# A change to a kernel

A Trainium2 kernel in raw Bass. Each change is traced through the code before it is run; then its result is given, and at the end why.

## The inputs

From the reference program:

~~~python
D_MODEL = 1024
BATCH = 1
SEQ = 512
DEPTH = 2
N_META = 16
GRID_W = 64
N_HEADS = 8
N_KV_HEADS = 2
HEAD_DIM = 128
GQA_GROUP = N_HEADS // N_KV_HEADS
ATTN_WIDTH = N_HEADS * HEAD_DIM
KV_WIDTH = N_KV_HEADS * HEAD_DIM
ROT_HALF = HEAD_DIM // 2
ROPE_THETA = 10000.0
Q_BLOCK = 128
F_GROUPS = 4
F_GROUP_DIM = 128
F_WIDTH = F_GROUPS * F_GROUP_DIM
N_BRANCH = 2
IN_WIDTH = 2 * F_WIDTH + 2 * ATTN_WIDTH + 2 * KV_WIDTH + N_BRANCH * D_MODEL
EPS = 1e-6
kernel_name = "hybrid_fnet_axialgqa_gated_encoder"
_drawn_inputs = setup_inputs
def setup_inputs(seed: int = 0) -> dict:
    key = jax.random.key(seed)
    ks = jax.random.split(key, 12)
    f32 = jnp.float32
    x = jax.random.normal(ks[0], (BATCH, SEQ, D_MODEL), f32)
    meta_tokens = jax.random.normal(ks[1], (N_META, D_MODEL), f32)
    norm_g = 1.0 + 0.02 * jax.random.normal(ks[2], (DEPTH, D_MODEL), f32)
    w_in = jax.random.normal(ks[3], (DEPTH, D_MODEL, IN_WIDTH), f32) * D_MODEL ** -0.5
    b_gate = 0.02 * jax.random.normal(ks[4], (DEPTH, N_BRANCH * D_MODEL), f32)
    q_norm_g = 1.0 + 0.02 * jax.random.normal(ks[5], (DEPTH, HEAD_DIM), f32)
    k_norm_g = 1.0 + 0.02 * jax.random.normal(ks[6], (DEPTH, HEAD_DIM), f32)
    w_fmix = jax.random.normal(ks[7], (DEPTH, F_GROUPS, F_GROUP_DIM, F_GROUP_DIM), f32) * F_GROUP_DIM ** -0.5
    w_fproj = jax.random.normal(ks[8], (DEPTH, F_WIDTH, D_MODEL), f32) * F_WIDTH ** -0.5
    w_aproj = jax.random.normal(ks[9], (DEPTH, ATTN_WIDTH, D_MODEL), f32) * ATTN_WIDTH ** -0.5
    w_out = jax.random.normal(ks[10], (DEPTH, D_MODEL, D_MODEL), f32) * D_MODEL ** -0.5
    return {"x": x, "meta_tokens": meta_tokens, "norm_g": norm_g, "w_in": w_in, "b_gate": b_gate,
            "q_norm_g": q_norm_g, "k_norm_g": k_norm_g, "w_fmix": w_fmix, "w_fproj": w_fproj,
            "w_aproj": w_aproj, "w_out": w_out}
def setup_inputs(seed=0):
    import zlib
    import numpy as np
    out = dict(_drawn_inputs(seed))
    spreads = {}
    factors = {'norm_g': 5.81, 'b_gate': 8.0, 'q_norm_g': 8.0, 'k_norm_g': 8.0}
    for name, (base, spread) in spreads.items():
        noise = np.random.default_rng([zlib.crc32(name.encode()), seed]).standard_normal(out[name].shape)
        drawn = base * np.exp(spread * noise) if base else spread * noise
        out[name] = __import__('jax').numpy.asarray(drawn.astype(out[name].dtype))
    for name, factor in factors.items():
        out[name] = (out[name] * factor).astype(out[name].dtype)
    return out
~~~

## The kernel

This version passes the check below. Parts that the changes do not touch are left out, as marked.

~~~python
from contextlib import ExitStack
import numpy as np
import concourse.bass as bass
from concourse import mybir
F32, F32R = mybir.dt.float32, mybir.dt.float32r
ALU, ACT, AX = mybir.AluOpType, mybir.ActivationFunctionType, mybir.AxisListType
P = 128
D, SEQ, DEPTH, META = 1024, 512, 2, 16
S = SEQ + META
NC = D // P
HALF = S // 2
HEADS, KV, GQA, HD = 8, 2, 4, 128
FG = 4
# ... lines 14 to 24 left out
C_FVAL, C_FGATE, C_Q, C_K, C_V = 0, 512, 1024, 2048, 2304
C_AGATE, C_GF, C_GA = 2560, 3584, 4608
T_K0, T_K1, T_Q0, T_V0, T_V1 = range(5)
T_HEAD = 5
T_FG0 = T_HEAD + 14
T_FOUR = T_HEAD + 16
# ... lines 31 to 37 stand in the diff
U_A = U_CW + 1
UL = U_A + FG
W_RMS, W_K0, W_K1 = range(3)
W_HEAD = 3
W_M0 = W_HEAD + 4 * HEADS
W_F = W_M0 + KV
# ... lines 44 to 46 left out
O_M0 = O_HEAD + 2 * HEADS
O_SW = O_M0 + 2 * KV
O_B = O_SW + 1
OL = O_B + FG
QT_M0 = 4 * HEADS
QTL = QT_M0 + KV
ROPES = 10
R_H, R_K0, R_K1, R_Q0 = range(4)
R_QM = R_Q0 + HEADS
RL = R_QM + 1
Q_COL, M_COL = 8, 12
NORMS = 3
A_M0 = HEADS
ATT = A_M0 + KV
H_FG, H_MIX, HL = HEADS, HEADS + FG, HEADS + FG + 2 * NC
def program(nc, x, meta, norm_g, w_in, b_gate, q_g, k_g, w_fmix, w_fproj, w_aproj, w_out,
            eye, rope, dft_pos, dft_ch, out):
    with ExitStack() as ctx:
# ... lines 65 to 79 left out
        rot = sb("rot", [P, 4, S])
# ... lines 81 to 122 left out
        ropes = [[slot(n) for n in (2, 3, 5, 6)], [fgate[:, n, :] for n in range(4)]]
        v_t = slot(7, 2).rearrange("p (a b) -> p a b", a=2)
# ... lines 125 to 136 left out
        turn = ps("turn", [P, 512])
# ... lines 138 to 152 left out
        turn_full, turn_free = sem("turn_full"), sem("turn_free")
        score_full, score_free = sem("score_full"), sem("score_free")
        mixed_full, mixed_free = sem("mixed_full"), sem("mixed_free")
        rs_ready = sem("rs_ready")
        diag_ready = sem("diag_ready")
        rot_loaded, rot_ready = sem("rot_loaded"), sem("rot_ready")
        swapped = [sem("swapped0"), sem("swapped1")]
        rsq_ready = sem("rsq_ready")
        rope_parts = sem("rope_parts")
        rope_ready = sem("rope_ready")
        rope_hi = sem("rope_hi")
        rope_done = sem("rope_done")
# ... lines 165 to 194 left out
        def slot_of(T, odd):
            return T % 2 if odd is None else odd
        @block.sync
        def _(sp):
# ... lines 199 to 204 left out
            def load(l, T, w, col, odd=None, rows=D, of=None):
                of = l if of is None else of
                s = slot_of(T, odd)
                wait_apart(sp, w_ready, l * TL + T + 1)
                sp.dma_start(w_raw[:, s, 0:rows // P, :],
                             w[of, :, bass.ds(col, P)].rearrange("(k p) f -> p k f", p=P)
                             ).then_inc(raw_landed[s], 16)
            def swap(l, T, unit, rp=0):
                raw, partner = ropes[rp][0], ropes[rp][1]
                wait_apart(sp, tile_taken, l * TL + T + 3)
                if not rp:
                    wait_apart(sp, rope_ready, l * ROPES + unit + 1)
                for q in range(4):
                    a, b = q * QUARTER, (q ^ 1) * QUARTER
                    sp.dma_start(partner[a:a + QUARTER, :], raw[b:b + QUARTER, :]).then_inc(swapped[rp], 16)
            load(0, T_K0, w_in, C_K)
            load(0, T_K1, w_in, C_K + P)
            with sp.Fori(0, DEPTH) as l:
                load(l, T_Q0, w_in, C_Q)
                wait_apart(sp, rope_done, l * ROPES + 1)
                sp.dma_start(rot[:, 0:2, :], rope).then_inc(rot_loaded, 16)
                sp.dma_start(rot[:, 2:4, :], rope).then_inc(rot_loaded, 16)
                load(l, T_V0, w_in, C_V)
                load(l, T_V1, w_in, C_V + P)
                swap(l, T_K0, 0)
                swap(l, T_K1, 1, 1)
                load(l, T_HEAD, w_in, C_Q + P)
# ... lines 232 to 249 stand in the diff
                wait_apart(sp, silu_ready, l * HEADS + HEADS)
# ... lines 251 to 256 stand in the diff
                load(l, T_FOUR + 6, w_in, C_FVAL + 3 * P)
                with sp.Fori(0, NC) as j:
                    load(l, T_MIX + 4 * j, w_in, C_GF + P * j, odd=0)
                    load(l, T_MIX + 1 + 4 * j, w_in, C_GA + P * j, odd=1)
                    load(l, T_MIX + 2 + 4 * j, w_aproj, P * j, odd=0)
                    load(l, T_MIX + 3 + 4 * j, w_fproj, P * j, odd=1, rows=FG * P)
                with sp.Fori(0, NC // 2) as j:
                    load(l, T_OUT + 2 * j, w_out, 2 * P * j, odd=0)
                    load(l, T_OUT + 1 + 2 * j, w_out, P + 2 * P * j, odd=1)
                load(l, TL, w_in, C_K, of=DEPTH - 1 - l)
                load(l, TL + 1, w_in, C_K + P, of=DEPTH - 1 - l)
# ... lines 268 to 273 left out
        def _(pe):
            def passes(dst, whi, wlo, mhi, mlo, first, last, done=None):
                for n, (w, m) in enumerate(((wlo, mhi), (whi, mlo), (whi, mhi))):
                    for b in range(len(dst)):
                        i = pe.matmul(dst[b], w, m[b], start=first and n == 0, stop=last and n == 2)
                if done is not None:
# ... lines 280 to 282 left out
            def tile(l, T, k0=0, k1=NC, odd=None, hi=x_hi, lo=x_lo, chunks=NC, ahead=None):
                s = slot_of(T, odd)
                if k0 == 0:
                    pe.wait_ge(w_ready, l * TL + T + 3)
                    pe.wait_ge(tile_taken, l * TL + T + 1)
                for k in range(k0, min(k1, chunks)):
                    if ahead is not None:
                        ahead(k)
                    passes([acc[:, s, 0, 0:HALF], acc[:, s, 1, 0:HALF]], w_hi[:, s, k, :], w_lo[:, s, k, :],
                           cols(hi[:, k, :]), cols(lo[:, k, :]), k == 0, k == chunks - 1,
                           tile_done if k == chunks - 1 else None)
            def sum_squares(l, use, src):
                pe.wait_ge(turn_free, l * UL + use + 1)
# ... lines 296 to 298 left out
                i.then_inc(turn_full, 1)
            def broadcast(l, n, use):
# ... lines 301 to 303 left out
                    c = NT * (t % 3)
                    i = pe.matmul(score[:, t // 3, c:c + NT], ones[0:NT, :],
                                  diag[0:NT, NT * t:NT * (t + 1)], start=True, stop=True)
                i.then_inc(score_full, 1)
            def turn_values(l, kv):
                pe.wait_ge(tile_taken, l * TL + T_V0 + kv + 3)
                pe.wait_ge(turn_free, l * UL + U_V0 + kv + 1)
                pe.wait_ge(mixed_free, l * OL + O_V0 + kv + 1)
                for c in range(4):
                    i = pe.transpose(turn[:, c * P:(c + 1) * P], v_t[:, kv, c * P:(c + 1) * P], ident[:])
                i.then_inc(turn_full, 1)
                pe.transpose(mixed[0:META, 0:P], v_t[:, kv, TAIL:S], ident[:]).then_inc(mixed_full, 1)
            def q_norm(l, use, unit):
                pe.wait_ge(rsq_ready, l * ROPES + unit + 2)
                pe.wait_ge(turn_free, l * UL + use + 1)
                for t in range(ROW_TILES):
                    i = pe.matmul(turn[:, t:t + 1], rp_sq[:, META + P * t:META + P * (t + 1)], ones[:, 0:1],
                                  start=True, stop=True)
                i.then_inc(turn_full, 1)
# ... lines 323 to 326 left out
            def turn_probs(l, q, use, s, n, tail_at, tail_last):
                pe.wait_ge(turn_free, l * UL + use + 1)
# ... lines 329 to 334 left out
                i.then_inc(turn_full, 1)
            def weigh_values(l, use, last_use, kv, n):
                pe.wait_ge(turn_free, l * UL + last_use + 2)
# ... lines 338 to 344 left out
            def query(l, w, t, kv):
                a = META + P * t
                scores(l, w + t, q_hi[:, a:a + P], q_lo[:, a:a + P], kv, P)
            def turned(l, q, u, o, t):
# ... lines 349 to 379 stand in the diff
                       kv, 4 * META)
            def turned_meta(l, kv):
                pe.wait_ge(mixed_free, l * OL + O_M0 + 2 * kv + 1)
                turn_probs(l, QT_M0 + kv, U_M0 + kv, kv, 4 * META, 0, True)
# ... lines 384 to 392 left out
            def positions(l, g):
                pe.wait_ge(score_free, l * WL + W_F + g + 2)
                pe.wait_ge(ft_ready, l + 1)
                for part, (bank, free, full, use) in enumerate(((turn, turn_free, turn_full, l * UL + U_A),
# ... lines 397 to 417 left out
            with pe.Fori(0, DEPTH) as l:
# ... lines 419 to 422 left out
                sum_squares(l, U_RMS, sqsum)
# ... lines 424 to 427 left out
                pe.wait_ge(rsq_ready, l * ROPES + 2)
                sum_squares(l, U_K0, rp_sq)
                tile(l, T_Q0, 4, NC)
                pe.wait_ge(rsq_ready, l * ROPES + 3)
                sum_squares(l, U_K1, silu)
# ... lines 433 to 468 stand in the diff
                with pe.Fori(1, FG - 1) as g:
                    tile(l, T_FOUR + 2 * g, 0, 3, odd=1)
                    positions(l, g - 1)
                    tile(l, T_FOUR + 2 * g, 3, NC, odd=1)
                    tile(l, T_FOUR + 1 + 2 * g, odd=0)
                    channels(l, g)
                tile(l, T_FOUR + 6, 0, 3)
                positions(l, FG - 2)
                tile(l, T_FOUR + 6, 3, NC)
# ... lines 478 to 488 left out
                with pe.Fori(1, NC) as j:
# ... lines 490 to 492 left out
                with pe.Fori(0, NC // 2) as j:
# ... lines 494 to 506 left out
        def _(act):
            def split_hi(l, T, odd=None, n=NC):
                s = slot_of(T, odd)
                act.wait_ge(raw_landed[s], 8 * TL * l + 8 * (T - s) + 16)
                act.wait_ge(tile_done, l * TL + T + 1)
                act.activation(w_hi[:, s, 0:n, :], w_raw[:, s, 0:n, :], ACT.Copy).then_inc(w_hi_ready, 1)
# ... lines 513 to 517 left out
            def square(l, T, norm_use, rp=0):
                act.wait_ge(tile_taken, l * TL + T + 3)
                act.wait_ge(turn_full, l * UL + norm_use + 1)
                act.activation(silu if rp else rp_sq, ropes[rp][0], ACT.Square).then_inc(rsq_ready, 1)
            def q_square(l, T, norm_use, h):
                act.wait_ge(tile_taken, l * TL + T + 3)
                act.activation(qm_sq[:, h, :], ropes[0][0][:, 0:META], ACT.Square)
                square(l, T, norm_use)
            def k_hi_part(l, kv):
                act.wait_ge(score_free, l * WL + W_K0 + kv + 2)
                act.activation(k_hi[:, kv, :], ropes[kv][3], ACT.Copy).then_inc(rope_hi, 1)
            def q_hi_part(l, h, unit):
                act.wait_ge(rope_ready, l * ROPES + unit + 2)
                act.activation(qm_hi[:, h, :], ropes[0][2][:, 0:META], ACT.Copy)
                act.activation(q_hi, ropes[0][2], ACT.Copy).then_inc(rope_hi, 1)
            def value_hi(l, kv):
                act.wait_ge(turn_full, l * UL + U_V0 + kv + 1)
                act.wait_ge(mixed_full, l * OL + O_V0 + kv + 1)
                act.activation(v_hi[0:META, kv, 4, :], mixed[0:META, 0:P], ACT.Copy)
                act.activation(v_hi[:, kv, 0:4, :], turn[:, :].rearrange("p (c d) -> p c d", c=4),
                               ACT.Copy).then_inc(v_hi_ready, 1)
            def exps(l, q, s, n, col, slot_use):
                act.wait_ge(bias_ready, l * QTL + q + 1)
                act.wait_ge(turn_full, l * UL + slot_use + 1)
                act.activation(halves(prob[0:n, s, :]), score[0:n, :, 0:HALF], ACT.Exp, bias=nbias[0:n, s:s + 1],
                               scale=rs[0:n, col:col + 1], accum_out=rsum[0:n, s:s + 1]).then_inc(score_free, 1)
            def probs_hi(l, use, n, at, o):
                act.wait_ge(turn_full, l * UL + use + 1)
# ... lines 546 to 548 left out
            def tail_hi_part(l, o, n):
                act.wait_ge(mixed_full, l * OL + o + 1)
                act.activation(tail_hi[0:META, 0:n], mixed[0:META, 0:n], ACT.Copy).then_inc(tail_hi_ready, 1)
# ... lines 552 to 554 left out
            def att_hi_part(l, n, o):
                act.wait_ge(mixed_free, l * OL + o + 2)
                if isinstance(n, int) and n >= A_M0:
# ... lines 558 to 562 left out
            def meta_exps(l, kv):
                exps(l, QT_M0 + kv, kv, 4 * META, M_COL + kv, U_M0 - 3 + kv)
            def meta_probs_hi(l, kv):
                probs_hi(l, U_M0 + kv, 4 * META, 0, O_M0 + 2 * kv)
# ... lines 567 to 591 stand in the diff
                act.wait_ge(score_full, l * WL + W_F + g)
                act.activation(xf_hi, fold, ACT.Copy).then_inc(fold_hi_ready, 1)
            def channels_hi_part(l, g):
# ... lines 595 to 610 left out
            def mix(l, j):
                T = T_MIX + 4 * j
                split_hi(l, T + 4, odd=0)
                split_hi(l, T + 5, odd=1)
# ... lines 615 to 623 left out
            for c in range(NC):
                absorb(c, c, c % 2)
                if c < 2:
                    split_hi(0, T_K0 + c)
            with act.Fori(0, DEPTH) as l:
                split_hi(l, T_Q0)
                square(l, T_K0, U_RMS)
                split_hi(l, T_V0)
                square(l, T_K1, U_RMS, 1)
                split_hi(l, T_V1)
                q_square(l, T_Q0, U_K0, 0)
# ... lines 635 to 654 stand in the diff
                               ACT.Copy).then_inc(ft_hi_ready, 1)
# ... lines 656 to 662 stand in the diff
                split_hi(l, T_FOUR + 3)
                gate_tanh(l, T_FOUR + 1, fgate[:, 1, :])
                channels_hi_part(l, 0)
                with act.Fori(1, FG - 1) as g:
                    sines(l, g - 1)
                    z_hi_part(l, g - 1)
                    split_hi(l, T_FOUR + 2 + 2 * g, odd=1)
                    fold_hi_part(l, g)
                    split_hi(l, T_FOUR + 3 + 2 * g, odd=0)
                    gate_tanh(l, T_FOUR + 1 + 2 * g, fgate[:, g + 1, :])
# ... lines 673 to 675 left out
                split_hi(l, T_MIX + 1)
                fold_hi_part(l, FG - 1)
                split_hi(l, T_MIX + 2)
# ... lines 679 to 682 left out
                split_hi(l, T_MIX + 3, n=FG)
                gate_of_mix(l, 0, 1)
                mix(l, 0)
                with act.Fori(1, NC) as j:
                    split_hi(l, T_MIX + 2 + 4 * j, odd=0)
                    gate_of_mix(l, j, 0)
                    split_hi(l, T_MIX + 3 + 4 * j, odd=1, n=FG)
                    gate_of_mix(l, j, 1)
                    mix(l, j)
                with act.Fori(0, NC // 2) as j:
                    for b in range(2):
                        split_hi(l, T_OUT + 2 + 2 * j + b, odd=b)
# ... lines 695 to 699 left out
        def _(dve):
            def split_lo(l, T, odd=None, n=NC):
                s = slot_of(T, odd)
                dve.wait_ge(w_hi_ready, l * TL + T + 1)
                dve.tensor_tensor(w_lo[:, s, 0:n, :], w_raw[:, s, 0:n, :], w_hi[:, s, 0:n, :].bitcast(F32),
                                  ALU.subtract).then_inc(w_ready, 1)
            def result(s):
                return acc[:, s, :, 0:HALF]
            def take(l, T, dst, odd=None):
                dve.wait_ge(tile_done, l * TL + T + 3)
                dve.tensor_tensor(halves(dst), result(slot_of(T, odd)), halves(rstd[:]), ALU.mult).then_inc(tile_taken, 1)
            def take_rope(l, T, unit, odd=None, rp=0):
                if not rp:
                    dve.wait_ge(rsq_ready, l * ROPES + unit + 1)
                    dve.wait_ge(rope_ready, l * ROPES + unit + 1)
                take(l, T, ropes[rp][0], odd)
            def absorb(n, gain_l, c, s):
                dve.wait_ge(x_ready, n + 1)
                dve.tensor_scalar(xg[:, s, :], h_t[:, c, :], ngain[:, gain_l, bass.ds(c, 1)], None,
                                  ALU.mult).then_inc(xg_ready, 1)
            def mean_squares(l, use, r, rows, at, n, scale, eps):
                dve.wait_ge(turn_full, l * UL + use + 1)
                dve.wait_ge(rs_ready, l * RL + r + 1)
                dve.tensor_scalar(ms[0:rows, at:at + n], turn[0:rows, 0:n], scale, eps, ALU.mult, ALU.add
                                  ).then_inc(turn_free, 1)
            def diagonals(l, r, n):
                dve.wait_ge(rs_ready, l * RL + r + 2)
                for t in range(NP_):
# ... lines 728 to 744 stand in the diff
                dve.tensor_tensor(halves(ropes[kv][3]), score[:, :, 0:HALF], halves(ropes[kv][2]), ALU.mult
                                  ).then_inc(score_free, 1)
            def value_lo(l, kv):
                dve.wait_ge(v_hi_ready, l * KV + kv + 1)
                dve.tensor_tensor(v_lo[0:META, kv, 4, :], mixed[0:META, 0:P], v_hi[0:META, kv, 4, :].bitcast(F32),
                                  ALU.subtract).then_inc(mixed_free, 1)
                dve.tensor_tensor(v_lo[:, kv, 0:4, :], turn[:, :].rearrange("p (c d) -> p c d", c=4),
                                  v_hi[:, kv, 0:4, :].bitcast(F32), ALU.subtract).then_inc(turn_free, 1)
            def maximum(l, w, q, s, n, col, r):
                dve.wait_ge(score_full, l * WL + w + 1)
                dve.tensor_reduce(rmax[0:n, s:s + 1], score[0:n, :, 0:HALF], AX.XY, ALU.max).then_inc(max_ready, 1)
                dve.wait_ge(max_ready, l * QTL + q + 1)
                dve.wait_ge(rs_ready, l * RL + r + 2)
                dve.tensor_scalar(nbias[0:n, s:s + 1], rmax[0:n, s:s + 1], rs[0:n, col:col + 1], -1.0,
                                  ALU.mult, ALU.mult).then_inc(bias_ready, 1)
            def inverse(l, w, s, n):
                dve.wait_ge(score_free, l * WL + w + 2)
                dve.reciprocal(rinv[0:n, s:s + 1], rsum[0:n, s:s + 1]).then_inc(rinv_ready, 1)
            def probs_lo(l, q, n, at):
                dve.wait_ge(pt_hi_ready, l * QTL + q + 1)
                dve.tensor_tensor(pt_lo[:, :, at:at + n], turn[:, 0:4 * n].rearrange("p (c q) -> p c q", c=4),
                                  pt_hi[:, :, at:at + n].bitcast(F32), ALU.subtract).then_inc(turn_free, 1)
            def tail_lo_part(l, n_tail, n):
                dve.wait_ge(tail_hi_ready, l * ATT + n_tail + 1)
                dve.tensor_tensor(tail_lo[0:META, 0:n], mixed[0:META, 0:n], tail_hi[0:META, 0:n].bitcast(F32),
                                  ALU.subtract).then_inc(mixed_free, 1)
            def silus(l, T, h):
                dve.wait_ge(tanh_ready, l * HL + h + 1)
                dve.wait_ge(tile_taken, l * TL + T + 3)
                dve.scalar_tensor_tensor(agm[:, h, :], ag_th[:, 0:META], 1.0, ag_raw[:, 0:META], ALU.add, ALU.mult)
                dve.scalar_tensor_tensor(silu, ag_th, 1.0, ag_raw, ALU.add, ALU.mult).then_inc(silu_ready, 1)
            def output(l, n, o, dst, src, gate):
                dve.wait_ge(mixed_full, l * OL + o + 1)
                dve.wait_ge(att_done, l * ATT + n + 1)
                dve.scalar_tensor_tensor(dst, src, 0.5, gate, ALU.mult, ALU.mult).then_inc(mixed_free, 1)
# ... lines 780 to 813 stand in the diff
                probs_lo(l, QT_M0 + kv, 4 * META, 0)
                tail_lo_part(l, A_M0 + kv, 4 * META)
            def meta_output(l, kv):
                output(l, A_M0 + kv, O_M0 + 2 * kv + 1, att[:, 0:4 * META], mixed[:, 0:4 * META],
                       flat(agm[:, 4 * kv:4 * kv + 4, :]))
            def fourier_gate(l, T, g):
                dve.wait_ge(tanh_ready, l * HL + H_FG + g + 1)
                dve.wait_ge(tile_taken, l * TL + T + 3)
                dve.scalar_tensor_tensor(fgate[:, g, :], ag_th, 1.0, fgate[:, g, :], ALU.add, ALU.mult
                                         ).then_inc(fgate_ready, 1)
# ... lines 824 to 826 left out
            def fold_group(l, g, T):
                take(l, T, fv, odd=1)
# ... lines 829 to 831 left out
                dve.tensor_tensor(fold[:, 0, 1:FOLD], fv[:, 1:FOLD], fv[:, S - 1:FOLD:-1], ALU.add)
# ... lines 833 to 839 left out
            def unfold(l, g):
                dve.wait_ge(turn_full, l * UL + U_A + g + 1)
# ... lines 842 to 844 left out
                dve.tensor_tensor(fz[:, S - 1:FOLD:-1], turn[:, 1:FOLD], fb[:, 1:FOLD], ALU.add).then_inc(turn_free, 1)
                dve.wait_ge(turn_free, l * UL + U_A + g + 2)
                dve.wait_ge(fgate_ready, l * FG + g + 1)
                dve.scalar_tensor_tensor(fz, fz, 0.5, fgate[:, g, :], ALU.mult, ALU.mult).then_inc(z_gated, 1)
            def gated(l, j, b):
                T = T_MIX + 4 * j
# ... lines 851 to 854 left out
                dve.scalar_tensor_tensor(halves(y), halves(g), 1.0, result(b), ALU.add, ALU.mult
                                         ).then_inc(tile_taken, 1)
                split_lo(l, T + 4 + b, odd=b)
            for s, n in ((w_ready, 2), (tile_taken, 2), (turn_free, 1), (score_free, 1), (mixed_free, 1)):
# ... lines 859 to 862 left out
            def init_sums(c):
# ... lines 864 to 866 left out
                else:
                    dve.wait_ge(hsq_added, c + 2)
                    dve.tensor_tensor(sqsum[:], sqsum[:], hsq[:, c % 2, :], ALU.add).then_inc(hsq_added, 1)
            dve.wait_ge(gain_in, 16)
            for c in range(NC):
# ... lines 872 to 879 left out
                if c == 3:
                    split_lo(0, T_K0)
            init_sums(NC - 1)
            split_lo(0, T_K1)
            dve.wait_ge(param_in, 16 * PARAMS)
            dve.wait_ge(bias_in, 16)
            dve.tensor_scalar(bhalf[:], bhalf[:], 0.5, None, ALU.mult).then_inc(const_ready, 1)
            with dve.Fori(0, DEPTH) as l:
                mean_squares(l, U_RMS, R_H, NT, 0, NP_, 1.0 / D, EPS)
                diagonals(l, R_H, 0)
                split_lo(l, T_Q0)
# ... lines 891 to 895 left out
                for n in range(4):
                    i = dve.tensor_scalar(rot[:, n, :], rot[:, n, :], gains[:, l, n:n + 1], None, ALU.mult)
                i.then_inc(rot_ready, 1)
                take_rope(l, T_K1, 1, rp=1)
                split_lo(l, T_V0)
                dve.wait_ge(rot_ready, l + 1)
                rotate(l, 0, 2, T_K0, split=0)
                mean_squares(l, U_K0, R_K0, NT, 0, NP_, 1.0 / HD, EPS)
                rotate(l, 1, 2, T_K1, rp=1)
                diagonals(l, R_K0, 1)
                take_rope(l, T_Q0, 2)
                split_lo(l, T_V1)
                mean_squares(l, U_K1, R_K1, NT, 0, NP_, 1.0 / HD, EPS)
                scale_k(l, 0)
# ... lines 910 to 938 stand in the diff
                         ft_hi[0:FT], ft_ready)
                take(l, T_FOUR + 1, fgate[:, 1, :])
                split_lo(l, T_FOUR + 3)
                channels_lo_part(l, 0)
                fourier_gate(l, T_FOUR + 1, 1)
                with dve.Fori(1, FG - 1) as g:
                    unfold(l, g - 1)
                    fold_group(l, g, T_FOUR + 2 * g)
                    split_lo(l, T_FOUR + 2 + 2 * g, odd=1)
                    take(l, T_FOUR + 1 + 2 * g, fgate[:, g + 1, :], odd=0)
                    split_lo(l, T_FOUR + 3 + 2 * g, odd=0)
                    channels_lo_part(l, g)
                    fourier_gate(l, T_FOUR + 1 + 2 * g, g + 1)
                unfold(l, FG - 2)
                fold_group(l, FG - 1, T_FOUR + 6)
                split_lo(l, T_MIX + 1)
                take(l, T_MIX, gf)
                split_lo(l, T_MIX + 2)
                channels_lo_part(l, FG - 1)
                unfold(l, FG - 1)
                take(l, T_MIX + 1, ga)
                split_lo(l, T_MIX + 3, n=FG)
                for b in range(2):
                    gated(l, 0, b)
                with dve.Fori(1, NC) as j:
                    T = T_MIX + 4 * j
                    dve.wait_ge(tile_taken, l * TL + T + 2)
                    take(l, T, gf, odd=0)
                    split_lo(l, T + 2, odd=0)
                    take(l, T + 1, ga, odd=1)
                    split_lo(l, T + 3, odd=1, n=FG)
                    for b in range(2):
                        gated(l, j, b)
                with dve.Fori(0, NC // 2) as j:
                    for b in range(2):
                        T, c = T_OUT + 2 * j + b, 2 * j + b
                        dve.wait_ge(tile_done, l * TL + T + 3)
                        dve.scalar_tensor_tensor(halves(h_t[:, c, :]), result(b), 0.5, halves(h_t[:, c, :]),
                                                 ALU.mult, ALU.add).then_inc(tile_taken, 1)
                        dve.wait_ge(tile_taken, l * TL + T + 3)
                        absorb(l * NC + NC + c, l + 1, c, b)
                        split_lo(l, T + 2, odd=b)
# ... lines 981 to 984 left out
        def _(pool):
# ... lines 986 to 990 left out
            def absorb(n, c, s, first):
                x_lo_part(n, c, s)
                wait_apart(pool, hsq_ready, n + 1)
                if first:
                    pool.tensor_copy(sqsum[:], hsq[:, s, :]).then_inc(hsq_added, 1)
                else:
                    pool.wait_ge(hsq_added, n + 2)
                    pool.tensor_tensor(sqsum[:], sqsum[:], hsq[:, s, :], ALU.add).then_inc(hsq_added, 1)
            def power(l, use, rows, at, n, exps_at=None):
                pool.wait_ge(turn_free, l * UL + use + 2)
                if exps_at is not None:
# ... lines 1002 to 1004 left out
            def k_lo_part(l, kv, n):
                pool.wait_ge(rope_hi, l * ROPES + n + 1)
                minus(k_lo[:, kv, :], ropes[kv][3], k_hi[:, kv, :], rope_done)
            def q_lo_part(l, h, n):
                pool.wait_ge(rope_hi, l * ROPES + n + 1)
                src = ropes[0][2]
                pool.tensor_tensor(qm_lo[:, h, :], src[:, 0:META], qm_hi[:, h, :].bitcast(F32), ALU.subtract)
                minus(q_lo, src, q_hi, rope_done)
            def normalise(l, q, s, n):
                wait_apart(pool, rinv_ready, l * QTL + q + 1)
                pool.tensor_scalar(prob[0:n, s, :], prob[0:n, s, :], rinv[0:n, s:s + 1], 1.0, ALU.mult,
                                   ALU.mult).then_inc(prob_ready, 1)
            def att_lo_part(l, n):
                pool.wait_ge(att_hi_ready, l * ATT + n + 1)
                if isinstance(n, int) and n >= A_M0:
                    c, src = slice(4 * (n - A_M0), 4 * (n - A_M0) + 4), att[:, 0:4 * META]
                    minus(att_lo[:, c, 0:META], src.rearrange("p (a b) -> p a b", a=4), att_hi[:, c, 0:META], att_done)
# ... lines 1022 to 1036 stand in the diff
                pool.sem_inc(s, n)
            pool.wait_ge(const_ready, 3)
            pool.dma_start(ngain[:, 0:DEPTH, :], norm_g.rearrange("l (c p) -> p l c", p=P)).then_inc(gain_in, 16)
            pool.dma_start(bhalf[:], b_gate.rearrange("l (c p) -> p l c", p=P)).then_inc(bias_in, 16)
            for c in range(NC):
                x_lo_part(c, c, c % 2)
            with pool.Fori(0, DEPTH) as l:
                power(l, U_RMS, NT, 0, NP_)
                power(l, U_K0, NT, 0, NP_)
                power(l, U_K1, NT, 0, NP_)
                k_lo_part(l, 0, 0)
# ... lines 1048 to 1059 stand in the diff
                with pool.Fori(1, FG) as g:
                    pool.wait_ge(z_hi_ready, l * FG + g + 1)
                    minus(z_lo[:, g - 1, :], fz, z_hi[:, g - 1, :], z_ready)
                    pool.wait_ge(fold_hi_ready, l * FG + g + 1)
# ... lines 1064 to 1066 left out
                with pool.Fori(0, NC) as j:
                    pool.wait_ge(tile_taken, l * TL + T_MIX + 4 * j + 6)
                    pool.wait_ge(m_done, l * NC + j + 1)
                    pool.tensor_tensor(mm, yf, ya, ALU.add).then_inc(m_ready, 1)
# ... lines 1071 to 1075 left out
                with pool.Fori(1, NC // 2) as j:
# ... lines 1077 to 1100 left out
INPUTS = ["x", "meta_tokens", "norm_g", "w_in", "b_gate", "q_norm_g", "k_norm_g", "w_fmix", "w_fproj", "w_aproj",
# ... lines 1102 to 1115 left out
~~~

## The check

Each version is built for the chip and then run in the instruction-level simulator with its race detector on. The run must end, and the outputs must be finite and agree with the reference within bounds. A version can fail by a data race, a semaphore race, a deadlock, NaN or inf, wrong values, a read of memory that it has not written, or a refusal by the build. The simulator fills memory that was never written with NaN and refuses most reads of bytes that still belong to an earlier tile. The race detector takes semaphore waits and drains, with what follows from them, as order. Queue order serves between TensorE's matmuls and transposes, except in the row-tile case below; on another engine it does not order a compute instruction's write after an earlier compute instruction's read, whatever the distance. It also counts as data races, when nothing orders them, two engines on one PSUM bank and 32-partition quadrant, reads included; two matmuls from different row tiles of one tiling mode into one bank and quadrant; and two Pool instructions in which different Q7 cores both read or both write the same 16 partitions, the cores being counted from each operand's start partition. A wait on an engine's compute instruction covers its earlier compute instructions. Most reads of SBUF or PSUM bytes last written under another tensor's name are refused, padding included.

## Change 1, to the kernel above

~~~diff
--- before.py
+++ after.py
@@ -31,7 +31,7 @@
 T_MIX = T_FOUR + 7
 T_OUT = T_MIX + 4 * NC
 TL = T_OUT + NC
-U_RMS, U_K0, U_K1, U_Q0, U_V0, U_V1 = range(6)
+U_RMS, U_K0, U_K1, U_V0, U_Q0, U_V1 = range(6)
 U_HEAD = 6
 U_M0 = U_HEAD + 5 * HEADS
 U_CW = U_M0 + KV
@@ -232,18 +232,17 @@
                 swap(l, T_Q0, 2)
                 load(l, T_HEAD + 1, w_in, C_AGATE)
                 load(l, T_HEAD + 2, w_in, C_Q + 2 * P)
-                load(l, T_HEAD + 3, w_in, C_AGATE + P)
                 with sp.Fori(0, HEADS - 3) as h:
+                    load(l, T_HEAD + 3 + 2 * h, w_in, C_AGATE + P + P * h, odd=0)
                     swap(l, T_HEAD + 2 * h, 3 + h)
                     load(l, T_HEAD + 4 + 2 * h, w_in, C_Q + 3 * P + P * h, odd=1)
-                    load(l, T_HEAD + 5 + 2 * h, w_in, C_AGATE + 2 * P + P * h, odd=0)
+                load(l, T_HEAD + 13, w_in, C_AGATE + 6 * P)
                 swap(l, T_HEAD + 10, 8)
                 load(l, T_FG0, w_in, C_FGATE)
                 load(l, T_FG0 + 1, w_in, C_AGATE + 7 * P)
                 swap(l, T_HEAD + 12, 9)
                 load(l, T_FOUR, w_in, C_FVAL)
                 load(l, T_FOUR + 1, w_in, C_FGATE + P)
-                load(l, T_FOUR + 2, w_in, C_FVAL + P)
                 wait_apart(sp, rope_done, l * ROPES + ROPES + 1)
                 wait_apart(sp, turn_full, l * UL + U_HEAD + 5 * 6 + 5)
                 sp.dma_start(ft_raw[0:FT, :], dft_pos).then_inc(ft_loaded, 16)
@@ -251,6 +250,7 @@
                 sp.dma_start(ch_raw, dft_ch).then_inc(ft_loaded, 16)
                 sp.dma_start(fm_raw.rearrange("p (g c) -> p g c", g=FG),
                              w_fmix[l].rearrange("g d c -> d g c")).then_inc(ft_loaded, 16)
+                load(l, T_FOUR + 2, w_in, C_FVAL + P)
                 load(l, T_FOUR + 3, w_in, C_FGATE + 2 * P)
                 load(l, T_FOUR + 4, w_in, C_FVAL + 2 * P)
                 load(l, T_FOUR + 5, w_in, C_FGATE + 3 * P)
@@ -349,31 +349,32 @@
                 if t == 0:
                     pe.wait_ge(mixed_free, l * OL + o + 1)
                 turn_probs(l, q + t, u + t, t % 2, P, P * t, t == 3)
-            def head(l, h, kv, kv_next):
+            def head(l, h, kv, last=False):
                 A, B = T_HEAD + 2 * h, T_HEAD + 1 + 2 * h
                 u, w, o, q = U_HEAD + 5 * h, W_HEAD + 4 * h, O_HEAD + 2 * h, 4 * h
+                pe.wait_ge(rope_done, l * ROPES + h + (3 if isinstance(h, int) and h == 0 else 4))
+                query(l, w, 0, kv)
+                tile(l, A, 0, 3, odd=1)
                 query(l, w, 1, kv)
+                tile(l, A, 3, 4, odd=1)
                 turned(l, q, u, o, 0)
-                tile(l, A, 0, 4, odd=1)
+                tile(l, A, 4, NC, odd=1)
                 query(l, w, 2, kv)
                 turned(l, q, u, o, 1)
-                tile(l, A, 4, NC, odd=1)
+                tile(l, B, 0, 3, odd=0)
                 query(l, w, 3, kv)
                 turned(l, q, u, o, 2)
-                tile(l, B, 0, 4, odd=0)
+                tile(l, B, 3, 7, odd=0)
                 turned(l, q, u, o, 3)
-                tile(l, B, 4, NC, odd=0)
-                if kv_next is not None:
-                    q_norm(l, u + 4, 3 + h)
-                    pe.wait_ge(rope_done, l * ROPES + h + 5)
-                    query(l, w + 4, 0, kv_next)
-                else:
+                tile(l, B, 7, NC, odd=0)
+                if last:
                     pe.wait_ge(turn_free, l * UL + u + 5)
                     for kv_of in range(KV):
                         i = pe.matmul(turn[0:4 * META, kv_of:kv_of + 1], flat(qm_sq[:, 4 * kv_of:4 * kv_of + 4, :]),
                                       ones[:, 0:1], start=True, stop=True)
                     i.then_inc(turn_full, 1)
-                    meta_query(l, 0)
+                else:
+                    q_norm(l, u + 4, 3 + h)
                 weigh_values(l, o + 1, u + 3, kv, 4 * P)
             def meta_query(l, kv):
                 scores(l, W_M0 + kv, flat(qm_hi[:, 4 * kv:4 * kv + 4, :]), flat(qm_lo[:, 4 * kv:4 * kv + 4, :]),
@@ -433,36 +434,35 @@
                 tile(l, T_V0, 0, 4)
                 broadcast(l, 1, W_K0)
                 tile(l, T_V0, 4, NC)
+                tile(l, T_V1, 0, 4)
+                turn_values(l, 0)
+                tile(l, T_V1, 4, NC)
                 q_norm(l, U_Q0, 2)
                 broadcast(l, 2, W_K1)
-                tile(l, T_V1, 0, 4)
-                turn_values(l, 0)
-                tile(l, T_V1, 4, 6)
-                pe.wait_ge(rope_done, l * ROPES + 3)
-                query(l, W_HEAD, 0, 0)
-                tile(l, T_V1, 6, NC)
                 turn_values(l, 1)
-                with pe.Fori(0, GQA - 1) as h:
-                    head(l, h, 0, 0)
-                head(l, GQA - 1, 0, 1)
+                with pe.Fori(0, GQA) as h:
+                    head(l, h, 0)
                 with pe.Fori(GQA, HEADS - 1) as h:
-                    head(l, h, 1, 1)
-                head(l, HEADS - 1, 1, None)
+                    head(l, h, 1)
+                head(l, HEADS - 1, 1, True)
+                meta_query(l, 0)
+                tile(l, T_FOUR, 0, 3)
                 meta_query(l, 1)
+                tile(l, T_FOUR, 3, 4)
                 turned_meta(l, 0)
-                tile(l, T_FOUR, 0, 3)
+                tile(l, T_FOUR, 4, 6)
                 weigh_values(l, O_M0 + 1, U_M0, 0, 4 * META)
-                tile(l, T_FOUR, 3, 5)
+                tile(l, T_FOUR, 6, NC)
                 turned_meta(l, 1)
-                tile(l, T_FOUR, 5, NC)
+                tile(l, T_FOUR + 1, 0, 2)
                 weigh_values(l, O_M0 + 3, U_M0 + 1, 1, 4 * META)
                 pe.wait_ge(ft_loaded, l * 48 + 48)
                 pe.wait_ge(turn_free, l * UL + U_CW + 1)
                 pe.matmul(turn[:, :], ch_raw[:, 0:P], fm_raw, start=True, stop=True).then_inc(turn_full, 1)
-                tile(l, T_FOUR + 1, 0, 2)
+                tile(l, T_FOUR + 1, 2, 3)
                 pe.wait_ge(mixed_free, l * OL + O_SW + 1)
                 pe.matmul(mixed[:, :], ch_raw[:, P:2 * P], fm_raw, start=True, stop=True).then_inc(mixed_full, 1)
-                tile(l, T_FOUR + 1, 2, NC)
+                tile(l, T_FOUR + 1, 3, NC)
                 pe.wait_ge(turn_free, l * UL + U_CW + 2)
                 pe.wait_ge(mixed_free, l * OL + O_SW + 2)
                 channels(l, 0)
@@ -567,25 +567,22 @@
                 tail_hi_part(l, O_M0 + 2 * kv, 4 * META)
             def head(l, h, last=False):
                 u, o, q = U_HEAD + 5 * h, O_HEAD + 2 * h, 4 * h
+                exps(l, q, 0, P, Q_COL, u - 3)
+                exps(l, q + 1, 1, P, Q_COL + 1, u - 2)
                 probs_hi(l, u, P, 0, o)
-                exps(l, q + 1, 1, P, Q_COL + 1, u - 2)
                 probs_hi(l, u + 1, P, P, o)
                 exps(l, q + 2, 0, P, Q_COL + 2, u)
                 if not last:
-                    q_square(l, T_HEAD + 2 * h, u - 1 if not isinstance(h, int) or h else U_Q0, h + 1)
+                    q_square(l, T_HEAD + 2 * h, u - 1, h + 1)
+                split_hi(l, T_HEAD + 2 + 2 * h, odd=1)
                 probs_hi(l, u + 2, P, 2 * P, o)
                 exps(l, q + 3, 1, P, Q_COL + 3, u + 1)
-                split_hi(l, T_HEAD + 2 + 2 * h, odd=1)
+                tail_hi_part(l, o, 4 * P)
                 probs_hi(l, u + 3, P, 3 * P, o)
                 if not last:
                     q_hi_part(l, h + 1, 3 + h)
-                tail_hi_part(l, o, 4 * P)
                 split_hi(l, T_HEAD + 3 + 2 * h, odd=0)
                 gate_tanh(l, T_HEAD + 1 + 2 * h, ag_raw)
-                if last:
-                    meta_exps(l, 0)
-                else:
-                    exps(l, q + 4, 0, P, Q_COL, u + 2)
                 att_hi_part(l, h, o + 1)
             def fold_hi_part(l, g):
                 act.wait_ge(folded, l * FG + g + 1)
@@ -635,20 +632,21 @@
                 k_hi_part(l, 0)
                 split_hi(l, T_HEAD)
                 q_hi_part(l, 0, 2)
+                value_hi(l, 0)
+                split_hi(l, T_HEAD + 1)
                 k_hi_part(l, 1)
-                value_hi(l, 0)
-                exps(l, 0, 0, P, Q_COL, U_Q0)
-                split_hi(l, T_HEAD + 1)
                 value_hi(l, 1)
                 with act.Fori(0, HEADS - 1) as h:
                     head(l, h)
                 head(l, HEADS - 1, True)
+                meta_exps(l, 0)
+                meta_exps(l, 1)
                 meta_probs_hi(l, 0)
-                meta_exps(l, 1)
                 gate_tanh(l, T_FG0, fgate[:, 0, :])
                 att_hi_part(l, A_M0, O_M0 + 1)
+                split_hi(l, T_FOUR + 2)
                 meta_probs_hi(l, 1)
-                split_hi(l, T_FOUR + 2)
+                fold_hi_part(l, 0)
                 att_hi_part(l, A_M0 + 1, O_M0 + 3)
                 act.wait_ge(turn_full, l * UL + U_CW + 1)
                 act.activation(cw_hi[:, 0], turn[:, :].rearrange("p (g c) -> p g c", g=FG),
@@ -656,7 +654,6 @@
                 act.wait_ge(mixed_full, l * OL + O_SW + 1)
                 act.activation(cw_hi[:, 1], mixed[:, :].rearrange("p (g c) -> p g c", g=FG),
                                ACT.Copy).then_inc(ft_hi_ready, 1)
-                fold_hi_part(l, 0)
                 act.wait_ge(ft_loaded, l * 48 + 48)
                 act.activation(ft_hi[0:FT], ft_raw[0:FT, :].rearrange("p (a b c) -> p a b c", a=2, b=FCH),
                                ACT.Copy).then_inc(ft_hi_ready, 1)
@@ -728,17 +725,20 @@
                     i = dve.tensor_scalar(diag[0:NT, NT * t:NT * (t + 1)], ident[0:NT, 0:NT], rs[0:NT, t:t + 1],
                                           None, ALU.mult)
                 i.then_inc(diag_ready, 1)
-            def rotate(l, unit, table, T, rp=0, split=None):
-                raw, partner, turned, scratch = ropes[rp]
+            def rotate_cos(l, unit, table, T, rp=0, split=None):
                 if split is not None:
                     dve.wait_ge(rope_done, l * ROPES + split + 1)
                 dve.wait_ge(tile_taken, l * TL + T + 3)
-                dve.tensor_tensor(turned, raw, rot[:, table, :], ALU.mult).then_inc(rope_parts, 1)
-                before = l if rp else l * (ROPES - 1) + (0 if isinstance(unit, int) and unit == 0 else unit - 1)
-                dve.wait_ge(swapped[rp], 64 * before + 64)
-                dve.tensor_tensor(scratch, partner, rot[:, table + 1, :], ALU.mult).then_inc(rope_parts, 1)
+                dve.tensor_tensor(ropes[rp][2], ropes[rp][0], rot[:, table, :], ALU.mult).then_inc(rope_parts, 1)
+            def rotate_sin(l, unit, table, rp=0):
+                first = isinstance(unit, int) and unit == 0
+                dve.wait_ge(swapped[rp], 64 * (l if rp else l * (ROPES - 1) + (0 if first else unit - 1)) + 64)
+                dve.tensor_tensor(ropes[rp][3], ropes[rp][1], rot[:, table + 1, :], ALU.mult).then_inc(rope_parts, 1)
                 dve.wait_ge(rope_parts, l * 2 * ROPES + 2 * unit + 2)
-                dve.tensor_tensor(turned, turned, scratch, ALU.add).then_inc(rope_ready, 1)
+                dve.tensor_tensor(ropes[rp][2], ropes[rp][2], ropes[rp][3], ALU.add).then_inc(rope_ready, 1)
+            def rotate(l, unit, table, T, rp=0, split=None):
+                rotate_cos(l, unit, table, T, rp, split)
+                rotate_sin(l, unit, table, rp)
             def scale_k(l, kv):
                 dve.wait_ge(rope_ready, l * ROPES + kv + 2)
                 dve.wait_ge(score_full, l * WL + W_K0 + kv + 1)
@@ -780,34 +780,35 @@
             def head(l, h, last=False):
                 w, o, q = W_HEAD + 4 * h, O_HEAD + 2 * h, 4 * h
                 A, B, r = T_HEAD + 2 * h, T_HEAD + 1 + 2 * h, R_Q0 + h
+                maximum(l, w, q, 0, P, Q_COL, r)
+                split_lo(l, B, odd=0)
+                inverse(l, w, 0, P)
                 maximum(l, w + 1, q + 1, 1, P, Q_COL + 1, r)
+                inverse(l, w + 1, 1, P)
                 probs_lo(l, q, P, 0)
-                inverse(l, w + 1, 1, P)
-                maximum(l, w + 2, q + 2, 0, P, Q_COL + 2, r)
-                probs_lo(l, q + 1, P, P)
-                inverse(l, w + 2, 0, P)
                 if last:
                     take(l, A, fgate[:, 0, :], odd=1)
                 else:
                     take_rope(l, A, 3 + h, odd=1)
+                maximum(l, w + 2, q + 2, 0, P, Q_COL + 2, r)
+                probs_lo(l, q + 1, P, P)
+                inverse(l, w + 2, 0, P)
+                if not last:
+                    rotate_cos(l, 3 + h, 0, A, split=3 + h)
                 maximum(l, w + 3, q + 3, 1, P, Q_COL + 3, r)
                 probs_lo(l, q + 2, P, 2 * P)
                 inverse(l, w + 3, 1, P)
                 if not last:
-                    rotate(l, 3 + h, 0, A, split=3 + h)
-                split_lo(l, A + 2, odd=1)
+                    rotate_sin(l, 3 + h, 0)
+                tail_lo_part(l, h, 4 * P)
                 probs_lo(l, q + 3, P, 3 * P)
-                tail_lo_part(l, h, 4 * P)
                 take(l, B, ag_raw, odd=0)
                 if last:
                     mean_squares(l, U_HEAD + 5 * h + 4, R_QM, 4 * META, M_COL, KV, 1.0, HD * EPS)
-                    maximum(l, W_M0, QT_M0, 0, 4 * META, M_COL, R_QM)
                 else:
                     mean_squares(l, U_HEAD + 5 * h + 4, r + 1, P, Q_COL, ROW_TILES, 1.0, HD * EPS)
-                    maximum(l, w + 4, q + 4, 0, P, Q_COL, r + 1)
+                split_lo(l, A + 2, odd=1)
                 silus(l, B, h)
-                inverse(l, w + 4, 0, 4 * META if last else P)
-                split_lo(l, B + 2, odd=0)
                 dve.wait_ge(silu_ready, l * HEADS + h + 1)
                 output(l, h, o + 1, att[:, META:S], mixed[:, :], silu[:, META:S])
             def meta_probs_lo(l, kv):
@@ -910,29 +911,29 @@
                 diagonals(l, R_K1, 2)
                 rotate(l, 2, 0, T_Q0, split=1)
                 take(l, T_V0, v_t[:, 0, :])
+                split_lo(l, T_HEAD)
+                value_lo(l, 0)
+                take(l, T_V1, v_t[:, 1, :])
                 mean_squares(l, U_Q0, R_Q0, P, Q_COL, ROW_TILES, 1.0, HD * EPS)
-                split_lo(l, T_HEAD)
                 scale_k(l, 1)
-                value_lo(l, 0)
-                maximum(l, W_HEAD, 0, 0, P, Q_COL, R_Q0)
-                take(l, T_V1, v_t[:, 1, :])
-                inverse(l, W_HEAD, 0, P)
-                split_lo(l, T_HEAD + 1)
                 value_lo(l, 1)
                 with dve.Fori(0, HEADS - 1) as h:
                     head(l, h)
                 head(l, HEADS - 1, True)
+                maximum(l, W_M0, QT_M0, 0, 4 * META, M_COL, R_QM)
+                split_lo(l, T_FOUR + 1)
+                inverse(l, W_M0, 0, 4 * META)
                 maximum(l, W_M0 + 1, QT_M0 + 1, 1, 4 * META, M_COL + 1, R_QM)
+                inverse(l, W_M0 + 1, 1, 4 * META)
                 meta_probs_lo(l, 0)
-                inverse(l, W_M0 + 1, 1, 4 * META)
+                fourier_gate(l, T_FG0, 0)
                 meta_output(l, 0)
-                fourier_gate(l, T_FG0, 0)
-                meta_probs_lo(l, 1)
                 dve.memset(fold, 0.0).then_inc(fold_zero, 1)
                 dve.wait_ge(fold_zero, l + 1)
                 fold_group(l, 0, T_FOUR)
+                meta_probs_lo(l, 1)
+                split_lo(l, T_FOUR + 2)
                 meta_output(l, 1)
-                split_lo(l, T_FOUR + 2)
                 table_lo(l, 0, cw_lo[:, 0], turn[:, :].rearrange("p (g c) -> p g c", g=FG), cw_hi[:, 0], turn_free)
                 table_lo(l, 1, cw_lo[:, 1], mixed[:, :].rearrange("p (g c) -> p g c", g=FG), cw_hi[:, 1], mixed_free)
                 table_lo(l, 2, ft_lo[0:FT], ft_raw[0:FT, :].rearrange("p (a b c) -> p a b c", a=2, b=FCH),
@@ -1022,15 +1023,13 @@
                 else:
                     minus(att_lo[:, n, META:S], att[:, META:S], att_hi[:, n, META:S], att_done)
             def head(l, h, last=False):
-                for t in range(1, 4):
+                for t in range(4):
                     normalise(l, 4 * h + t, t % 2, P)
                 if last:
                     power(l, U_HEAD + 5 * h + 4, 4 * META, M_COL, KV)
-                    normalise(l, QT_M0, 0, 4 * META)
                 else:
                     q_lo_part(l, h + 1, 3 + h)
                     power(l, U_HEAD + 5 * h + 4, P, Q_COL, ROW_TILES, W_HEAD + 4 * h + 3)
-                    normalise(l, 4 * h + 4, 0, P)
                 att_lo_part(l, h)
             for s, n in ((x_ready, 2), (hsq_added, 2), (rs_ready, 1), (rsq_ready, 1), (rope_ready, 1), (rope_done, 1),
                          (att_done, 1), (fold_ready, 1), (z_ready, 1), (m_ready, 1), (m_done, 1)):
@@ -1048,12 +1047,12 @@
                 q_lo_part(l, 0, 1)
                 power(l, U_Q0, P, Q_COL, ROW_TILES)
                 k_lo_part(l, 1, 2)
-                normalise(l, 0, 0, P)
                 with pool.Fori(0, HEADS - 1) as h:
                     head(l, h)
                 head(l, HEADS - 1, True)
+                for kv in range(KV):
+                    normalise(l, QT_M0 + kv, kv, 4 * META)
                 att_lo_part(l, A_M0)
-                normalise(l, QT_M0 + 1, 1, 4 * META)
                 att_lo_part(l, A_M0 + 1)
                 pool.wait_ge(fold_hi_ready, l * FG + 1)
                 minus(xf_lo, fold, xf_hi, fold_ready)
~~~

### Trace

1. Hunks in order.
- `U_V0` and `U_Q0` swap numbers (now V0=3, Q0=4, V1=5).
- SP: in the loop, the line of the gate load moves before the swap; the order in which SP issues them stays the same. `T_HEAD + 13` follows the loop, and `T_FOUR + 2` moves behind the table DMAs.
- PE `head`: query 0 moves in with its own `rope_done` wait, tile pieces are cut differently, and `meta_query(0)` moves out.
- PE preamble and tail are reordered over `turn`, `mixed` and `score`.
- ACT `head`: both first exps lead, and the `q_square` use becomes `u - 1`. `tail_hi_part` moves before the last `probs_hi`.
- ACT tail: `meta_exps` pair first; `fold_hi_part(0)` earlier.
- DVE: `rotate` is split into cos and sin; `head`, preamble and tail are reordered.
- Pool: `normalise` covers t=0..3 in the head; both meta ones follow it.

2. Turn numbering. PE fills `turn` as RMS 0, K0 1, K1 2, `turn_values(0)` 3, `q_norm` 4, `turn_values(1)` 5. DVE frees it by `mean_squares` K1, `value_lo(0)`, `mean_squares` Q0, `value_lo(1)`. `turn_free` starts at 1, so `q_norm` needs 5 = 1 + uses 0..3. The orders agree. `mixed_free` still sees V0, then V1.

3. Preamble cycle? PE needs `value_lo(0)` before `q_norm`. DVE reaches `value_lo(0)` after `split_lo(T_HEAD)`, whose hi part ACT writes once T_V0 is done. `value_hi(0)` follows `q_hi_part(0)`, whose `rope_ready` 4 comes from `rotate(l, 2, ...)`, earlier on DVE. `take(l, T_V1...)` needs the tile that PE finishes before `q_norm`. `scale_k(1)` then needs `broadcast(l, 2, W_K1)`, right after `q_norm`. ACT `k_hi_part(1)` precedes `value_hi(1)`, and DVE has `scale_k(1)` before `value_lo(1)`. No cycle.

4. Is PE's `rope_done` target right? `h` inside the Fori is no int, so `h + 4` applies. Starting at 1, Pool adds k_lo 0, q_lo 0, k_lo 1, then q_lo 1 and on. h=0 needs 4: all three. h=1 needs 5, h=7 needs 11 = 1 + 10. Pool's k_lo 1 depends on nothing in the heads. Exact.

5. `prob` slots. `exps(l, q, 0, P, Q_COL, u - 3)`: for h=1, u=11, use 8 is t=2 of head 0, the last reader of slot 0. `u - 2` = 9 is t=3. For h=0 the wait is weaker, but `value_hi(1)` has already met `turn_full` 6. Meta: U_M0=46, uses 43 and 44 are t=2 and t=3 of head 7 (u=41). Covered.

6. Small statistics columns. Can DVE overwrite `rinv[0]` before Pool reads it? `inverse(w + 2)` waits on exps q+2, which waits for `turn_full` of t=0, which followed Pool's normalise. For `rsum[0]`, exps q+2 waits on `bias_ready` q+3, issued after `inverse(w, 0)`. `rmax` and `nbias` are reused after exps q. For `rs` column 8, `power` carries the last exps of the head. `maximum` at h=0 asks `rs_ready` 5 = 1 + four powers.

7. Rope split. `rotate_cos` writes `ropes[0][2]`; its older readers are ACT `q_hi_part(h)` and Pool `q_lo_part(h)`. `split=3 + h` asks `rope_done` ≥ 4+h, which is 1 + n=0..2+h; Pool's read waited on ACT's. The earlier DVE add is ordered by `rope_ready` in `take_rope`. `rope_parts` ≥ 2·unit+2 counts exactly cos and sin, as nothing else increments it between. Raw: `take_rope` for unit 3+h asks `rsq_ready` 4+h and `rope_ready` 4+h, so squares, swap and cos of the earlier unit are over. `q_hi` and `q_lo` are rewritten after `probs_hi(u + 3)`, hence after query 3.

8. `rp_sq` for h=0: `q_square` waits on use 5, after `q_norm` at use 4. For h=1 use 10 is the previous `q_norm`. Both cover the reader.

9. SP order, h=0: load T=8 waits for the lo part of T=6, which DVE does just after the first maximum. The swap of T=5 follows `take_rope`. Load T=9 waits for T=7's lo part, now at the end of DVE head 0. Does anything in head 0 need T=9? ACT splits T=7 and T=8 there; T=7 was loaded before the loop. In head 1, T=9 is needed after exps q+2, and the swap of T=7 sits behind load T=10, which needs T=8's lo part at head start. Last trip h=4: T=16 and T=17. Then T=18 waits for T=16's lo, early in head 5, followed by the swap. Column offsets: T_HEAD+3 gets AGATE+P, T_HEAD+13 gets AGATE+6P. Correct.

10. Middle head, across engines. DVE: max0, lo of B, inverse0, max1, inverse1, `probs_lo` 0. PE: query0, A part, query1 (needs exps 0), turned0 (Pool normalise 0), A end, query2, turned1 (needs `probs_lo` 0). DVE takes A, needing no turned1. Query3 lies behind `tile(l, B, 0, 3)`, needing B's lo, already done, and the previous B taken. ACT's `split_hi` of A+2 needs A done, which precedes turned1. Turned3 needs `probs_lo` q+2; DVE gets there after max3, released by query3. `rotate_sin` needs the swap only. Take B needs piece 7 after turned3, before `q_norm`. Pool's `att_lo_part(h)` needs the output of head h, which needs no later Pool work. It closes.

11. `mixed`: tail hi, tail lo, `weigh_values`, output keep their order; reading tails before the last `turn` copy adds no dependency. `silu` rewrite: turned0 of the next head waited on `mixed_free` from the output. `ag_raw` rewrite: the `silu_ready` wait stands between.

12. End of layer. ACT's meta exps each need their maximum; PE's second query waits for the first exps. `turned_meta(1)` needs `meta_output(0)`, which DVE issues before `fold_group(0)`. That group takes T_FOUR, complete before `turned_meta(1)`. ACT's `split_hi(T_FOUR + 2)` needs T_FOUR done and its load; SP's `silu_ready` wait is met in head 7. `fold_hi_part(0)` needs `folded`, issued before `meta_probs_lo(1)`. `att_hi_part(A_M0 + 1)` needs `meta_output(1)`, which needs no later ACT work. `gate_tanh(T_FG0)` overwrites `ag_th` after head 7's `silus`, because `meta_exps` waits on biases issued later. Pool's meta pair needs only `rinv`.

13. Storage overlaps: `fold` and `fv` are now written before `meta_probs_lo(1)`, and `xf_hi` before the second meta weighing is known complete. `fold_hi_part` still waits for `score_full` W_F, so both meta queries are finished. The declarations are left out, so whether these names share bytes with `prob` or `v_hi` is not shown; nothing printed says so.

14. PSUM: `take` reads `acc[:, 1]` while PE writes `acc[:, 0]`. The Trainium skill's PSUM page makes bank and quadrant the conflict unit; the two slots are the same double buffer, and `turn`, `mixed` and `score` are handed over by full/free pairs at every new position.

15. Weighing: all traced counts match and no cycle appears. The riskiest new access is the early `rotate_cos` write to `ropes[0][2]`, closed by `dve.wait_ge(rope_done, l * ROPES + split + 1)`. The residual doubt is a hidden alias of `fold` or `xf_hi`, which would be a race. The forecast is a pass.

Verdict before the run: it passes the check (chance of passing: 80 in 100).

### Result

The version failed with a data race.

~~~text
PsumBankConflict: PSUM bank conflict (core 0): PE WRITE(turn) and the earlier DVE READ(turn) both use PSUM bank 6, partitions 0-31, and nothing orders them: the earlier instruction is DVE instruction #86 and engine PE is only synchronized with DVE instructions through #85.
Prior Instruction I-4115 : DVE TensorScalarPtr wait:S[rs_ready]>=R[DVE_tmp_4072] out=[dt.float32@ms_set+8:[[16, 128], [1, 4]]] in=[dt.float32@turn_set:[[512, 128], [1, 4]], 1, 0.000128] op0=AluOpType.mult reverse0=False op1=AluOpType.add reverse1=False apply_transpose=False is_tensor_scalar_addr=False is_scalar_tensor_tensor=False is_tensor_tensor_scan=False negate_second_output=False  update:S[turn_free]++1
Current Instruction I-967 :  PE Matmult wait:S[mixed_free]>=R[PE_tmp_964] out=[dt.float32@turn_set:[[512, 128], [1, 128]]] in=[dt.float32@ident_set:[[128, 128], [1, 128]], dt.float32@arena_set+4224:[[5808, 128], [1, 128]]] start_tensor_calc=True stop_tensor_calc=True is_transpose=True tile_size=(128, 128) tile_position=(0, 0) 
~~~

## Trying a fix

The message sets a PE transpose into `turn` against DVE's `mean_squares` read of four columns (scale 1, eps 0.000128), the Q0 use; PE is synchronized with DVE only through #85. `turn_values(l, kv)` waits for `U_V0 + kv + 1`, which assumes adjacent value uses. The changed `U_` line makes them 3 and 5, with Q0 at 4. For kv=1 the wait is 5 = 1 + uses 0..3, met already by `value_lo(0)`; it must be 6, after Q0's `mean_squares`. Step 2 counted `q_norm` but not this wait. The repair must map kv to uses 3 and 5. Stepping by `2 * kv` keeps the new order. `value_hi` has the same slip on `turn_full`: 5 is `q_norm`, not the second value turn, though its later `mixed_full` wait covers it.

~~~diff
--- before.py
+++ after.py
@@ -308,5 +308,5 @@
             def turn_values(l, kv):
                 pe.wait_ge(tile_taken, l * TL + T_V0 + kv + 3)
-                pe.wait_ge(turn_free, l * UL + U_V0 + kv + 1)
+                pe.wait_ge(turn_free, l * UL + U_V0 + 2 * kv + 1)
                 pe.wait_ge(mixed_free, l * OL + O_V0 + kv + 1)
                 for c in range(4):
@@ -532,5 +532,5 @@
                 act.activation(q_hi, ropes[0][2], ACT.Copy).then_inc(rope_hi, 1)
             def value_hi(l, kv):
-                act.wait_ge(turn_full, l * UL + U_V0 + kv + 1)
+                act.wait_ge(turn_full, l * UL + U_V0 + 2 * kv + 1)
                 act.wait_ge(mixed_full, l * OL + O_V0 + kv + 1)
                 act.activation(v_hi[0:META, kv, 4, :], mixed[0:META, 0:P], ACT.Copy)
~~~

For kv=1 both waits become 6. PE then follows Q0's `mean_squares`, which needs only `q_norm` and the K1 power, both earlier, so no cycle arises; ACT waits for the sixth fill, which PE issues next. For kv=0 both stay 4. No increment changes. The remaining risk is a second fault further on that this one hid, such as left-out storage shared by `fold` or `xf_hi` in the reordered tail. A pass is likelier than not. Chance of passing: 80 in 100.

The patched version failed with a data race.

~~~text
RaceCondition: Single-core race (core 0)
WRITE(arena) without proper synchronization with prior op WRITE(arena) which is Pool instruction #94, but this WRITE is only synchronized with Pool instructions through #93.
Prior Instruction I-5106 :  PL TensorScalarPtr out=[dt.float32@arena_set+528:[[5808, 64], [1, 528]]] in=[dt.float32@arena_set+528:[[5808, 64], [1, 528]], dt.float32@rinv_set+1:[[2, 64], [1, 1]], 1] op0=AluOpType.mult reverse0=False op1=AluOpType.mult reverse1=False apply_transpose=False is_tensor_scalar_addr=False is_scalar_tensor_tensor=False is_tensor_tensor_scan=False negate_second_output=False  update:S[prob_ready]++1
Current Instruction I-4490 : DVE Memset out=[dt.float32@arena_set+528:[[5808, 128], [1, 534]]] mode=Const constant=0  update:S[fold_zero]++1
~~~

### A second try, on top of the first

The `turn` conflict is gone and a fault that it hid now shows. `fold` starts at arena+528, as does the [64, 528] block that Pool normalises with `rinv` column 1: `prob` slot 1 for the second meta group. Change 1 put the memset of `fold` before `meta_probs_lo(l, 1)`, which first tells DVE, through `pt_hi_ready` and `turn_full`, that Pool's write and PE's reads are over. Step 13 left this overlap open. DVE has to clear `fold` only afterwards, so the three fold lines move behind that call; a wait on `prob_ready` alone would miss PE's reads. ACT's early `fold_hi_part(l, 0)` has the same slip: it writes `xf_hi` before the second weighing is known complete. Its storage is left out, a likely overlap, so it returns behind the `cw_hi` copies.

~~~diff
--- before.py
+++ after.py
@@ -647,5 +647,4 @@
                 split_hi(l, T_FOUR + 2)
                 meta_probs_hi(l, 1)
-                fold_hi_part(l, 0)
                 att_hi_part(l, A_M0 + 1, O_M0 + 3)
                 act.wait_ge(turn_full, l * UL + U_CW + 1)
@@ -655,4 +654,5 @@
                 act.activation(cw_hi[:, 1], mixed[:, :].rearrange("p (g c) -> p g c", g=FG),
                                ACT.Copy).then_inc(ft_hi_ready, 1)
+                fold_hi_part(l, 0)
                 act.wait_ge(ft_loaded, l * 48 + 48)
                 act.activation(ft_hi[0:FT], ft_raw[0:FT, :].rearrange("p (a b c) -> p a b c", a=2, b=FCH),
@@ -929,8 +929,8 @@
                 fourier_gate(l, T_FG0, 0)
                 meta_output(l, 0)
+                meta_probs_lo(l, 1)
                 dve.memset(fold, 0.0).then_inc(fold_zero, 1)
                 dve.wait_ge(fold_zero, l + 1)
                 fold_group(l, 0, T_FOUR)
-                meta_probs_lo(l, 1)
                 split_lo(l, T_FOUR + 2)
                 meta_output(l, 1)
~~~

The memset now follows PE's last transposes of `prob` slot 1, and with them Pool's write. `meta_probs_lo(1)` needs `meta_output(0)`, already issued, and ACT's `meta_probs_hi(1)`, which needs no fold, so no cycle arises. `fold_hi_part(0)` still precedes PE's need of it, and no count changes. The risk is another overlap in the left-out storage or a later fault; the restored order of these accesses makes a pass likely. Chance of passing: 82 in 100.

The patched version passed the check.

The run confirms that both reported races are gone, in the simulator and not on a chip. The value waits cure the first; moving the three `fold` lines cures the second and gives up the early fold. The return of `fold_hi_part(l, 0)` rests on left-out declarations and was not tested alone, so it is not shown that the early call "has the same slip"; the return gives up the early write of `xf_hi` and may be more order than needed.

## Why change 1 failed

Use n of `turn` needs n + 1 on `turn_free`, which starts at 1; the old numbering kept V0 and V1 adjacent, so `U_V0 + kv + 1` was right. Arena bytes may be cleared only after the earlier writes and reads of them, which the old place of the memset ensured. A chip could be harmed by the first race too: by the Trainium skill's PSUM page a same-bank overlap is not arbitrated, and an early transpose destroys the query sums.

The trace in hindsight. Step 2 failed. It listed the uses correctly, then tested only `q_norm` and concluded "The orders agree". Evaluating the printed wait of `turn_values` for kv = 1 would have shown the race.

Step 5 misreads a line where it says `value_hi(1)` "has already met `turn_full` 6": the line waits for 5. The use 5 transposes are covered through `mixed_full`, so the step's conclusion holds. Step 14's claim that `turn` is handed over by full/free pairs "at every new position" fails at this position. Step 15's "all traced counts match" falls with it, and the riskiest access was not the `rotate_cos` write.

Step 13 raised the right storage doubt, and the second run confirmed it for `fold` and `prob`. The doubt about `xf_hi` stays open: the patched version moves its write back, and no run tested that write at the early place with the other faults gone.

To carry over. When a change renumbers the uses of a shared buffer, evaluate every wait that derives a use by arithmetic, such as `U_V0 + kv + 1`, for each value of its argument, and compare it, where it guards a fill, with the semaphore's starting value plus the number of frees due before that use, or, for a wait on the full side, with that semaphore's starting value plus the number of fills up to and including it. When it moves a write to scratch storage earlier, first establish which names share those bytes and order the write after the earlier reads and writes through those names.
